# A change to a kernel

A Trainium2 kernel in raw Bass for eight cores. Each change is traced through the code before it is run; then its result is given, and at the end why.

## The inputs

From the reference program:

~~~python
D_MODEL = 1024
BATCH = 8
SEQ = 4096
DEPTH = 1
DA_HEADS = 4
DA_V_DIM = D_MODEL // (2 * DA_HEADS)
DA_HEAD_DIM = DA_V_DIM // 2
A_QK = DA_HEADS * 2 * DA_HEAD_DIM
A_V = DA_HEADS * DA_V_DIM
Q_BLOCK = 128
GLA_HEADS = 4
GLA_DV = D_MODEL // (2 * GLA_HEADS)
GLA_DK = GLA_DV // 2
B_QK = GLA_HEADS * GLA_DK
B_V = GLA_HEADS * GLA_DV
GLA_GATE_RANK = 16
GLA_TAU = 16.0
GLA_CHUNK = 64
RMS_EPS = 1e-6
SPLITS = (A_QK, A_QK, A_V, A_V,
          B_QK, B_QK, B_V, B_V, GLA_GATE_RANK,
          D_MODEL, D_MODEL)
D_IN = sum(SPLITS)
kernel_name = 'hybrid_diffattn_gla_gated_merge'
def setup_inputs(seed: int = 0) -> dict:
    key = jax.random.key(seed)
    ks = jax.random.split(key, 16)
    L = DEPTH
    nrm = jax.random.normal
    f32 = jnp.float32
    return {
        'x': nrm(ks[0], (BATCH, SEQ, D_MODEL), f32),
        'g_pre': 1.0 + 0.05 * nrm(ks[1], (L, D_MODEL), f32),
        'w_in': nrm(ks[2], (L, D_MODEL, D_IN), f32) * D_MODEL ** -0.5,
        'lam_q1': 0.1 * nrm(ks[3], (L, DA_HEAD_DIM), f32),
        'lam_k1': 0.1 * nrm(ks[4], (L, DA_HEAD_DIM), f32),
        'lam_q2': 0.1 * nrm(ks[5], (L, DA_HEAD_DIM), f32),
        'lam_k2': 0.1 * nrm(ks[6], (L, DA_HEAD_DIM), f32),
        'g_sub_a': 1.0 + 0.05 * nrm(ks[7], (L, DA_V_DIM), f32),
        'w_alpha': nrm(ks[8], (L, GLA_GATE_RANK, B_QK), f32) * GLA_GATE_RANK ** -0.5,
        'b_alpha': 0.1 * nrm(ks[9], (L, B_QK), f32),
        'g_sub_b': 1.0 + 0.05 * nrm(ks[10], (L, GLA_DV), f32),
        'w_up_a': nrm(ks[11], (L, A_V, D_MODEL), f32) * A_V ** -0.5,
        'w_up_b': nrm(ks[12], (L, B_V, D_MODEL), f32) * B_V ** -0.5,
        'w_out': nrm(ks[13], (L, D_MODEL, D_MODEL), f32) * D_MODEL ** -0.5,
        'g_post': 1.0 + 0.05 * nrm(ks[14], (L, D_MODEL), f32),
    }
~~~

## The kernel

This version passes the check below. Parts that the changes do not touch are left out, as marked.

~~~python
import math
from contextlib import ExitStack
import numpy as np
import ml_dtypes
import concourse.bass as bass
import concourse.mybir as mybir
from concourse.bass_utils import run_bass_kernel_spmd
F32 = mybir.dt.float32
BF16 = mybir.dt.bfloat16
AF = mybir.ActivationFunctionType
ALU = mybir.AluOpType
AX = mybir.AxisListType
S = 4096
D = 1024
T = 512
NT = S // T
LAST = NT - 1
DIN = 5648
EPS = 1e-6
LAM_INIT = 0.8 - 0.6 * math.exp(-0.3 * 0)
SLOPES = [2.0 ** (-8.0 * (h + 1) / 4) for h in range(4)]
# ... lines 22 to 27 stand in the diff
for _nm, _col in (("QA", C_QA), ("KA", C_KA)):
    for _p in range(2):
        PIECES[f"{_nm}{_p}"] = ("fm", _col + 256 * _p)
# ... lines 31 to 41 left out
PID = {nm: i for i, nm in enumerate(PIECES)}
QKV = ["QA0", "QA1", "KA0", "KA1", "VA0", "VA1"]
# ... lines 44 to 47 left out
def loads():
    seq = [(nm, 1) for nm in QKV[4:6] + QKV[0:4]] + [(nm, 0) for nm in Z_PIECES + G_PIECES]
    for t in range(1, NT):
        seq += [(nm, t - 1) for nm in E_FIRST] + [(nm, t) for nm in Z_PIECES] + [(nm, t - 1) for nm in E_PIECES]
        seq += [(nm, t) for nm in G_PIECES]
        if t < LAST:
            seq += [(nm, t + 1) for nm in QKV]
    seq += [(nm, LAST) for nm in E_FIRST + ["GA1", "GB1", "U0", "GA2", "GB2", "U1", "GA3", "GB3", "U2", "U3"] + [f"WO{i}" for i in range(4)]]
    return seq
LOADS = loads()
# ... lines 58 to 63 stand in the diff
    return {"QA": ("q", t, 2 * p + 1), "KA": ("k", t, 2 * p + 1), "VA": ("v", t, 3), "ZA": ("za", t, 3), "VB": ("vb", t, 3),
            "ZB": ("zb", t, 3), "QB": ("qkb", t, 2 * p + 1), "GA": ("ga", t, 2 * p + 1), "GB": ("gb", t, 2 * p + 1),
            "U": ("ub", t, 2 * p + 1), "WO": ("wo", t, 3, 1)}[nm[:-1]]
def convs_of(i):
    order = sorted(FIRST.values())
    n = 0
    for j in order:
        per = 2 if PIECES[LOADS[j][0]][0] == "fm" else 1
        if j == i:
            return [list(range(n + per * q, n + per * q + per)) for q in range(4)]
# ... lines 74 to 85 left out
MODEL_ENGINES = ("pe", "act", "dve", "pool", "sp")
LATENCY = {"pe": 0.144, "act": 0.025, "dve": 0.025, "pool": 0.07, "sp": 0.04}
# ... lines 88 to 97 left out
class ModelEngine:
    def __init__(self, model, name):
# ... lines 100 to 103 left out
        self.last = None
# ... lines 105 to 107 left out
    def wait_ge(self, *event):
        self.settle()
        self.need = max(self.need, self.model.time_of(event))
    def on(self, part, *event):
        part.need = max(part.need, self.model.time_of(event))
        return part
    def part(self, time):
        self.settle()
        self.last = Part(time, self.need)
        self.need = 0.0
        return self.last
    def settle(self):
        p = self.last
        if p is None:
            return
        self.last = None
        start = max(self.now, p.need + LATENCY[self.name])
        end = start + p.time
        self.now = end - 0.06
        if self.name == "pe":
            self.now, end = end, end + 0.166
        elif self.name == "sp":
            self.now = start + 0.43
            self.model.dma = max(self.model.dma, start + 1.0) + p.time
            end = self.model.dma + 0.9
        self.since = start
        for e in p.events:
            self.model.when[e] = end
    def matmul(self, out, lhsT, rhs, start, stop, skip_group_check=False):
        tiles = (128 // lhsT.shape[0]) * (128 // out.shape[0])
        switch = 0.095 if (tiles > 1) != self.tiled else 0.0
        self.tiled = tiles > 1
        return self.part(out.free_size() / 2400.0 / tiles + 0.0025 + switch)
    def transpose(self, out, in_, identity):
        return self.matmul(out, in_, identity, True, True)
    def activation(self, out, in_, func, scale=1.0, bias=0.0, accum_out=None):
# ... lines 144 to 147 left out
        return self.part(0.065 + 0.00104 * out.free_size() + load + staged + (0.09 if accum_out is not None else 0.0))
# ... lines 149 to 172 left out
    def dma_start(self, out, in_):
        return self.part(min(out.nbytes(), in_.nbytes()) / 250000.0)
class Model:
# ... lines 176 to 182 left out
    def inc(self, part, sem, *events, by=1):
        part.events += events
    def time_of(self, event):
        return self.when.get(event, 0.0)
# ... lines 187 to 193 left out
    def late(self, events):
        events = [e for n in events for e in ([n] if isinstance(n, tuple) else n())]
        return max([self.when.get(e, self.now("pe") + 50.0) + LATENCY["pe"] - self.now("pe") for e in events] + [0.0])
# ... lines 197 to 203 stand in the diff
    chains = []
    def chain_off(key, *steps):
        chains.append([key, list(steps), None])
    def advance(c):
        _, _, fn = c[1].pop(0)
        c[2] = None
        if not c[1]:
            chains.remove(c)
        fn()
    def is_due(c):
        e, needs, _ = c[1][0]
# ... lines 215 to 221 left out
        if c[2] is None:
            c[2] = t
        return now(e) <= t + SLACK or t > c[2] + PATIENCE
    def run_due():
        again = True
        while again:
            again = False
            for c in list(chains):
                if c in chains and is_due(c):
# ... lines 231 to 240 stand in the diff
                while len(c[1]) > left:
                    advance(c)
    idle = ["f0", "f1", "q0", "q1", "q2"]
# ... lines 244 to 248 left out
    def take():
        b = min(idle, key=bank_time)
        idle.remove(b)
        uses[b] += 1
        return b, uses[b] - 1
    def give(bn):
        idle.append(bn[0])
# ... lines 256 to 259 left out
    xs = {"loaded": 0, "limit": 1, "extra": False}
# ... lines 261 to 270 left out
    def x_load(done=None):
        if done is not None:
            del x_owner[done]
        while xs["loaded"] < min(len(XROWS), xs["limit"]):
            i = xs["loaded"]
            k = x_free(i)
            if k is None:
# ... lines 278 to 280 left out
            put("x_load", i, k, x_before.get(k))
            x_before[k] = i
            xs["loaded"] += 1
            g = XROWS[i]
            if XROWS.index(g) == i:
# ... lines 286 to 295 left out
    def x_take(g, again=False):
        i = XROWS.index(g)
        if again:
            i = XROWS.index(g, i + 1)
        assert i < xs["loaded"]
        return i
# ... lines 302 to 308 stand in the diff
    def stage_piece(i):
        nm = LOADS[i][0]
        parts = []
        for part in range(4):
            n = count["stage"]
            count["stage"] += 1
            put("stage_load", i, part, n)
            for half in range(2 if PIECES[nm][0] == "fm" else 1):
                parts.append(("conv", i, part, half, n))
# ... lines 318 to 324 stand in the diff
    def flush(keep):
        while len(pend) > keep:
            for p in pend.pop(0)[1]:
                run_part(p)
    def store(slot):
        put("w_store", owed.pop(slot)[1])
    def convert():
        while pend and mode["ahead"]:
            p = pend[0][1][0]
# ... lines 334 to 338 left out
            run_part(pend[0][1].pop(0))
            if not pend[0][1]:
                pend.pop(0)
    def tick():
        convert()
        if mode["calm"]:
            for slot in list(owed):
                owed[slot][0] += 1
                if owed[slot][0] > 3:
# ... lines 348 to 367 stand in the diff
        return i
    def weights_in(names):
        def events():
            i = ring["used"]
            res = []
            for j in range(i, i + len(names)):
                res += [("conv", c) for q in convs_of(j) for c in q] if FIRST[LOADS[j][0]] == j else [("w_load", j)]
# ... lines 375 to 382 stand in the diff
            def f():
                if lo == 0:
                    st["b"] = take()
                group(lo, hi, *st["b"])
                if hi == n:
# ... lines 388 to 397 left out
    def before(units, fn, *more):
        c, f0, needs, banks = units[0]
        return [(c, lambda: (fn(), f0()), [*needs, *more], banks)] + units[1:]
# ... lines 401 to 404 left out
    def rows_in(t):
        return [("hT", 4 * t + s) for s in range(4)]
    def fm_chain(key, t, jj, load_of, evict):
        return chain(8, lambda lo, hi, *b: put("fm", key, t, jj, load_of(), lo, hi, *b), evict, rows_in(t))
    def fm_piece(kind, t, nm, p, ev):
        st = {}
        units = []
        for jj in range(2):
            j = 2 * p + jj
            units += fm_chain((kind, t, j), t, jj, lambda: st["i"], lambda *b, j=j: put(ev, t, j, *b))
        return then(before(units, lambda: st.update(i=acquire(nm)), weights_in([nm])), release)
    def tm_row(kind, t, s, loads_of, ev):
        return chain(8, lambda lo, hi, *b: put("tm", (kind, t, s), t, s, *loads_of(), lo, hi, *b), lambda *b: put(ev, t, s, *b), [("hT", 4 * t + s)])
    def tm_chunk(kind, t, names, ev):
# ... lines 419 to 422 left out
        return then(before(units, lambda: st.update(i=[acquire(n) for n in names]), weights_in(names)), lambda: release(2))
# ... lines 424 to 435 left out
        put("a_tr", 4 * t + s, *once())
    def rows_done(t):
# ... lines 438 to 444 stand in the diff
    def bstep(c, needs, *args):
        return (c, lambda: put(*args, *once()), needs, 1)
    def u_glaproj(t):
        u_lr = chain(8, lambda lo, hi, *b: put("lr", t, lo, hi, *b), lambda *b: put("lr_out", t, *b), rows_in(t), cost=0.08)
# ... lines 449 to 451 left out
        alpha = before(alpha, lambda: finish("fin", t - 1, 1), *stored(1))
# ... lines 453 to 461 left out
        qku = fm_piece("qkb", t, "QB0", 0, "qkb_out") + fm_piece("qkb", t, "QB1", 1, "qkb_out")
        return u_lr, vbu[0:2] + alpha + vbu[2:] + zbu + before(qku, lambda: finish("decay", t), ("eblast", t))
    def core_units(t, k, scrap):
# ... lines 465 to 472 left out
        for s in range(4):
            core += [bstep(0.45 * k, [("khT", t, 1)], "g_at", t, s)]
            core += before([bstep(0.46 * k, [("ATs", t, s), ] + ([("stbf", t if s else t - 1, (s - 1) % 4)] if t + s else [])
# ... lines 476 to 482 left out
    def u_e(t):
        last = t == LAST
        order = []
        for p in range(4):
            st = {}
            gates = []
            own = last and p % 2 == 0
            for j in range(2):
                jj = 2 * p + j
                for nm in ("a", "b"):
                    u = fm_chain(("g" + nm, t, jj), t, j, lambda st=st, nm=nm: st[nm],
                                 lambda *b, nm=nm, jj=jj, own=own: put("gate_out", t, nm, jj, own, *b))
                    if j == 0:
                        u = before(u, lambda st=st, nm=nm, p=p: st.update({nm: acquire(f"G{nm.upper()}{p}")}), weights_in([nm]))
# ... lines 497 to 499 left out
            for j in range(2):
                jj = 2 * p + j
                for nm in ("a", "b"):
                    u = chain(4, lambda lo, hi, *b, st=st, nm=nm, jj=jj: put("up", nm, t, jj, st["u"], *b),
                              lambda *b, nm=nm, jj=jj, own=own: put("up_out", nm, t, jj, own, *b),
                              [("gaT", t, k) for k in range(4)] if nm == "a" else [("gbT", t, 3)])
                    if j == 0 and nm == "a":
                        u = before(u, lambda st=st, p=p: (heads_done(t), st.update(u=acquire(f"U{p}"))), weights_in("U"))
                    if nm == "b":
                        u = before(u, lambda: finish("ew", t, 3))
# ... lines 510 to 585 left out
    def pass_time(wait):
        first = None
        for c in chains:
            e, needs, _ = c[1][0]
            if all(n in model.when for n in needs):
                at = max([model.when[n] for n in needs] + [0.0])
                at = max(at + LATENCY["pe"], now("pe") + bank_late(1)) if e == "pe" else max(at, now(e))
                if first is None or at < first[0]:
                    first = (at, c)
        if pend and mode["ahead"]:
            p = pend[0][1][0]
            at = max(model.time_of(("staged", p[4])), now(conv_by(count["conv"]))) if p[0] == "conv" else 0.0
            if first is None or at < first[0]:
                first = (at, None)
        if first is None or first[0] >= now("pe") + wait:
            return False
        if first[1] is not None:
            advance(first[1])
        else:
            run_part(pend[0][1].pop(0))
            if not pend[0][1]:
                pend.pop(0)
        return True
    def run_stage(attend, segments):
        length = [sum(u[0] for u in attend) + 0.1, sum(u[0] for m, s in segments for u in m + s)]
        done = [0.0, 0.0]
        for main, side in segments:
            parts = [sum(u[0] for u in main), sum(u[0] for u in side)]
            gone = [0.0, 0.0]
            while main or side:
                ahead = done[1] / length[1] - done[0] / length[0]
                far = [gone[0] / max(parts[0], 0.1), 0.6 * gone[1] / max(parts[1], 0.1)]
                choice = [(max(-ahead, 0.0) * DRIFT, 0, attend)] if attend else []
                for k, units in ((0, main), (1, side)):
                    if units:
                        choice.append((max(ahead, 0.0) * DRIFT + max(far[k] - far[1 - k], 0.0) * SIDE if main and side else max(ahead, 0.0) * DRIFT,
                                       k + 1, units))
                def waits(c):
# ... lines 624 to 627 left out
                    if u[3] == 4 and all(units[0][3] for units in (main, side) if units):
                        first = now("pe") + wait + 0.45
                        wait += max(min(bank_late(5) + now("pe"), max(first, now("act")) + 0.75) - first - 0.2, 0.0)
# ... lines 631 to 647 left out
    def get(*names):
        for nm in names:
            st[nm] = acquire(nm)
    def pro_fm(kind, t, nm):
# ... lines 652 to 656 left out
        return units if t else before(units, lambda: get(nm), weights_in([nm]))
    def pro_qkv(t):
        rows = [tm_row("v", t, s, lambda: (st["VA0"], st["VA1"]), "v_out") for s in range(4)]
        q = pro_fm("q", t, "QA0") + pro_fm("q", t, "QA1")
        k = pro_fm("k", t, "KA0") + pro_fm("k", t, "KA1")
        if t == 0:
            rows[0] = before(rows[0], lambda: get("VA0", "VA1"), weights_in(["VA0", "VA1"]))
            return sum(rows, []) + q + k
        return then(sum(rows, []), lambda: release(2)) + then(q, lambda: release(2)) + then(k, lambda: release(2))
    mode["ahead"] = True
# ... lines 667 to 669 left out
    w_next()
    w_next()
    x_limit(4)
# ... lines 673 to 684 stand in the diff
    last_e = u_e(LAST)
    for t in range(NT):
# ... lines 687 to 695 stand in the diff
                def products(p):
                    sums = [("free", 1, 4 * p[0] + p[1] - 1)] if p[2] == 0 and p[0] + p[1] > 0 else []
                    sums += [("sz", "za", 0, 3)] if p[0] == 0 and p[1] > 1 else []
                    return 0.45, lambda: pv(*p), sums + [("P", *p, m) for m in range(2)], 0
                if prev:
                    attend.append(products(prev[0]))
                attend.append((0.85, lambda h=h, kb=kb: scores(t, h, kb), [("KT", kb // 4, h), ("QT", t, h)], 4))
                if prev:
                    attend[-1:] = then(attend[-1:], products(prev[1])[1])
                prev = [(t, h, kb), (t, h, kb + 1)]
        run_stage(attend, stage_units(t))
        if t == 0:
            put("constants", 2)
            x_limit(len(XROWS))
    pv(*prev[0])
    pv(*prev[1])
    mode["tail"] = True
    run_units(last_e[0][4:] + last_e[1] + u_f(LAST))
    for s in range(4):
# ... lines 715 to 721 stand in the diff
    def __init__(self, known):
        self.known = known
        self.value = {}
        self.count = {}
        self.sems = {}
    def inc(self, ins, sem, *events, by=1):
        ins.then_inc(self.sems[sem], by)
        self.count[sem] = self.count.get(sem, 0) + by
        for e in events:
            assert e not in self.value, e
            self.value[e] = (sem, self.count[sem])
# ... lines 733 to 736 left out
class Queue:
    def __init__(self, engine, counts):
        self.engine = engine
        self.counts = counts
        self.held = {}
    def wait_ge(self, *event):
        sem, value = self.counts.at(event)
        if self.held.get(sem, 0) < value:
            self.engine.wait_ge(self.counts.sems[sem], value)
            self.held[sem] = value
    def on(self, ins, *event):
        sem, value = self.counts.at(event)
        if self.held.get(sem, 0) < value:
            ins._wait_ge(self.counts.sems[sem], value)
            self.held[sem] = value
        return ins
def _build(known=None):
    nc = bass.Bass("TRN2", target_bir_lowering=False)
    def din(name, shape, dt=F32):
        return nc.dram_tensor(name, shape, dt, kind="ExternalInput").ap()
# ... lines 757 to 762 left out
    smalls_d = din("smalls", [128, 12])
# ... lines 764 to 771 left out
    wsc = nc.dram_tensor("wsc", [30, 128, PCOL], BF16).ap()
    counts = Counts(known)
    with ExitStack() as es:
# ... lines 775 to 778 left out
        KT = SB("KT", [128, 4, S], BF16)
        V = SB("V", [128, 4 * NT, 4, 130], BF16)
        wring = SB("wring", [128, NSLOT, PCOL], BF16)
# ... lines 782 to 785 left out
        hT = [SB(f"hT{i}", [128, 8, T], BF16) for i in range(2)]
        QT = [SB(f"QT{i}", [128, 4, T], BF16) for i in range(2)]
        yT = SB("yT", [128, 8, T], BF16)
        szB = yT[:, 0:4, :]
        khT = yT[:, 4:6, :]
# ... lines 791 to 800 left out
        PT = [SB(f"PT{i}", [128, 2, 512], BF16) for i in range(2)]
# ... lines 802 to 816 left out
        smalls = SB("smalls", [128, 12], F32)
# ... lines 818 to 838 left out
        wlr_st = ztmp[:, 256:512].rearrange("p (kc c) -> p kc c", kc=8)
        BANK = {n: PSM(n, [128, 512], F32) for n in ("q0", "q1", "q2", "f0", "f1", "oa0", "oa1", "oa2")}
        poa = [BANK[f"oa{i}"] for i in range(3)]
        tmpo_h = tmpo[:].rearrange("p (a m) c -> p a m c", m=2)
        V_rows = V[:].rearrange("p a b c -> p (a b c)")
        XBUF = ([xb[i][:] for i in range(3)] + [scr[:, 2 * i:2 * i + 2, :].rearrange("p a b -> p (a b)") for i in range(3)]
# ... lines 845 to 850 stand in the diff
        def z_buf(s):
            zp = 2 * ((s + 2) % 3)
            return scr[:, zp:zp + 2, :]
        for nm in ENGINE_SEMS + DMA_SEMS:
            counts.sems[nm] = es.enter_context(nc.semaphore(nm))
        block = es.enter_context(nc.Block())
        def bview(b):
# ... lines 858 to 869 stand in the diff
            if kind == "up":
                return dst, src, lams[:, 6 + part // 2:7 + part // 2]
            return dst, src, None
        def tensor_program(engine, C):
# ... lines 874 to 877 left out
            def weights(i, part):
                if FIRST[LOADS[i][0]] != i:
                    pe.wait_ge("w_load", i)
# ... lines 881 to 883 left out
            def fm(key, t, jj, i, lo, hi, b, n):
                if lo == 0:
                    bank_free(b, n)
                    for s in range(4):
                        pe.wait_ge("hT", 4 * t + s)
# ... lines 889 to 895 stand in the diff
            def tm(key, t, s, i0, i1, lo, hi, b, n):
                if lo == 0:
                    bank_free(b, n)
                    pe.wait_ge("hT", 4 * t + s)
                for k in range(lo, hi):
# ... lines 901 to 907 stand in the diff
                bank_free(b, n)
                j = jj % 2
                if nm == "b":
                    pe.wait_ge("gbT", t, 3)
                for k in range(4):
                    if nm == "a":
                        pe.wait_ge("gaT", t, k)
# ... lines 915 to 921 stand in the diff
                    bank_free(b, n)
                for k in range(lo, hi):
                    pe.wait_ge("yT", t, k)
# ... lines 925 to 931 stand in the diff
            def lr(t, lo, hi, b, n):
                if lo == 0:
                    bank_free(b, n)
                    pe.wait_ge("setup")
                    for s in range(4):
                        pe.wait_ge("hT", 4 * t + s)
                for k in range(lo, hi):
                    g, half = k % 4, k // 4
                    mm = engine.matmul(out=BANK[b][32 * g:32 * g + 32, :], lhsT=wlr[:, 2 * g + half, :], rhs=hT[t % 2][:, 2 * g + half, :],
                                       start=half == 0, stop=half == 1)
                if hi == 8:
                    inc(mm, "pe_group", ("full", b, n))
            def alpha(t, c, b, n):
                bank_free(b, n)
                pe.wait_ge("lrT", t)
                mm = engine.matmul(out=BANK[b][:, :], lhsT=walpha[:, c * 128:(c + 1) * 128], rhs=lrT, start=True, stop=True)
                inc(mm, "pe_group", ("full", b, n))
            def a_tr(g, b, n):
# ... lines 950 to 954 left out
                for kc in range(8):
                    mm = engine.transpose(out=v[:, kc, :], in_=hb[g % 2][:, kc * 128:(kc + 1) * 128], identity=ident[:])
                inc(mm, "pe_group", ("full", b, n), ("mm", "a_tr", g))
            def scores(t, h, kb, todo):
                for k, m, b, n in todo:
# ... lines 960 to 962 left out
                    pe.wait_ge("KT", k // 4, h)
                    pe.wait_ge("QT", t, h)
                    mm = engine.matmul(out=BANK[b][:, c0:512], lhsT=KT[64 * m:64 * m + 64, h, k * 128:(k + 1) * 128],
                                       rhs=QT[t % 2][64 * m:64 * m + 64, h, c0:512], start=True, stop=True)
                    if r < 0:
                        inc(mm, "pe_scores", ("full", b, n))
                for k, m, b, n in todo:
                    r = k - 4 * t
                    if r >= 0:
                        pe.wait_ge("const", 1)
                        mm = engine.matmul(out=BANK[b][:, 128 * r:128 * r + 128], lhsT=ident[:, :], rhs=negm[:, :], start=False, stop=True,
                                           skip_group_check=True)
                        inc(mm, "pe_scores", ("full", b, n))
# ... lines 976 to 982 stand in the diff
                        i = 2 * a + m
                        bank, lo = i // 3, (i % 3) * 130
                        if kb == 0 and i in (0, 4, 6) and 4 * t + h > 0:
                            pe.wait_ge("free", bank, 4 * t + h - 1)
                        mm = engine.matmul(out=poa[bank][:, lo:lo + 129], lhsT=PT[kb % 2][:, m, a * 128:(a + 1) * 128], rhs=V[:, kb, h, 0:129],
                                           start=kb == 0 and i in (0, 4, 6), stop=False, skip_group_check=True)
                        events = []
                        if r >= 1 and i == (2, 5, 7)[r - 1]:
                            events.append(("heads", t, h, r - 1))
                        if kb % 2 == 1 and i == 7:
                            events.append(("pv", t, h, kb))
                        if events:
                            inc(mm, "pe_heads", *events)
            def p4(t, h, b, n):
# ... lines 997 to 999 left out
                for a in range(4):
                    mm = engine.transpose(out=v[:, a, :], in_=gtA[h % 2][:, a, :], identity=ident[:])
                inc(mm, "pe_group", ("full", b, n))
            def g_khat(t, b, n):
# ... lines 1004 to 1006 left out
                for s in range(4):
                    for c in range(2):
                        mm = engine.transpose(out=v[:, c * 4 + s, :], in_=khT[:, c, s * 128:(s + 1) * 128], identity=ident[:])
                inc(mm, "pe_group", ("full", b, n))
            def g_at(t, s, b, n):
                bank_free(b, n)
                pe.wait_ge("khT", t, 1)
                for c in range(2):
                    mm = engine.matmul(out=BANK[b][:, c * 256:(c + 1) * 256], lhsT=ktT[:, c, s * 128:(s + 1) * 128],
                                       rhs=qtT[:, c, :, s * 128:(s + 1) * 128], start=True, stop=True)
                inc(mm, "pe_group", ("full", b, n))
            def g_o(t, s, b, n):
# ... lines 1019 to 1023 left out
                for hd in range(4):
                    c, hh = hd // 2, hd % 2
                    sl = slice(hd * 128, (hd + 1) * 128)
                    engine.matmul(out=BANK[b][:, sl], lhsT=qtT[:, c, hh, s * 128:(s + 1) * 128], rhs=stbf[:, c, :], start=True, stop=False)
                    pe.wait_ge("ATs", t, s)
                    mm = engine.matmul(out=BANK[b][:, sl], lhsT=ATs[:, hd, :], rhs=vb[:, s, sl], start=False, stop=True)
                inc(mm, "pe_group", ("full", b, n))
            def g_s(t, s, b, n):
                bank_free(b, n)
                pe.wait_ge("khat", t)
                for c in range(2):
                    for hh in range(2):
                        hd = 2 * c + hh
                        mm = engine.matmul(out=BANK[b][64 * hh:64 * hh + 64, c * 128:(c + 1) * 128], lhsT=khat[:, s, c, 64 * hh:64 * hh + 64],
                                           rhs=vb[:, s, hd * 128:(hd + 1) * 128], start=True, stop=True)
                inc(mm, "pe_group", ("full", b, n))
            def g_tr(t, s, b, n):
# ... lines 1041 to 1043 left out
                for hd in range(4):
                    mm = engine.transpose(out=v[:, hd, :], in_=gtB[:, hd, :], identity=ident[:])
                inc(mm, "pe_group", ("full", b, n))
# ... lines 1047 to 1049 left out
        def scalar_program(engine, C):
            act, inc = C.queue(engine), C.inc
            def setup():
                ins = act.on(engine.activation(out=lams[:, 2:4], in_=lams[:, 0:2], func=AF.Exp), "lam_sums")
                inc(ins, "act_out", ("lam_exps",))
            def conv(i, part, half, n_stage, n):
# ... lines 1056 to 1065 stand in the diff
                    act.wait_ge("const", 0)
                ins = act.on(engine.activation(out=dst, in_=src, func=AF.Copy, scale=0.5 if sc is None else sc), "staged", n_stage)
                inc(ins, "act_out", ("conv", n))
            def a_stat(g, i, k):
                if g >= 4:
                    act.wait_ge("mm", "a_tr", g - 2)
# ... lines 1072 to 1076 left out
            def a_tr(g, b, n):
                if g % 2 == 1:
                    ins = act.on(engine.activation(out=hT[g // 4 % 2][:, :, (g % 4) * 128:(g % 4 + 1) * 128], in_=bview(b), func=AF.Copy),
                                 "full", b, n)
                    inc(ins, "act_out", ("free", b, n), ("hT", g))
            def silu(kind, t, s, b, n):
# ... lines 1083 to 1088 left out
                ins = act.on(engine.activation(out=ztmp[:], in_=BANK[b][:, :], func=AF.Tanh, scale=0.5), "full", b, n)
# ... lines 1090 to 1094 left out
            def alpha(t, c, b, n):
# ... lines 1096 to 1100 left out
                ins = act.on(engine.activation(out=gl[c], in_=BANK[b][:, :], func=AF.Exp, scale=-1.0, bias=nbal[:, c:c + 1]), "full", b, n)
# ... lines 1102 to 1115 left out
            def gate_out(t, nm, jj, own, b, n):
                if own and jj >= 4 or not own and jj >= (6 if t == LAST else 2):
                    act.wait_ge("yT", t, jj - (4 if t == LAST else 2))
# ... lines 1119 to 1122 left out
                ins = act.on(engine.activation(out=gate_buf(nm, t, jj, own), in_=BANK[b][:, :], func=AF.Tanh, scale=0.5), "full", b, n)
                inc(ins, "act_out", ("free", b, n), ("gate", nm, t, jj))
            def wo_out(t, s, hh, b, n):
# ... lines 1126 to 1130 left out
                ins = act.on(engine.activation(out=junk[:, :], in_=BANK[b][:, :], func=AF.Square, accum_out=ssz[:, i:i + 1]), "full", b, n)
                inc(ins, "act_out", ("ssz", t, s, hh))
            def scores(t, h, kb, todo):
                for k, m, b, n in todo:
                    r = k - 4 * t
                    c0 = 0 if r < 0 else 128 * r
                    if (k, m) == (kb + 1, 0) and (t, h, kb) != (0, 0, 0):
                        act.wait_ge("pv", *((t, h, kb - 1) if kb else (t, h - 1, 4 * t + 3) if h else (t - 1, 3, 4 * t - 1)))
                    ins = act.on(engine.activation(out=PT[k % 2][:, m, c0:512], in_=BANK[b][:, c0:512], func=AF.Exp,
                                                   bias=SLOPES[h] * (128.0 * r - 129.0), scale=1.0), "full", b, n)
                    inc(ins, "act_exp", ("free", b, n), ("P", t, h, k, m))
            does = {"setup": setup, "conv": conv, "a_stat": a_stat, "a_tr": a_tr, "za_out": za_out, "zb_out": zb_out, "alpha": alpha,
                    "soft": soft, "decay": decay, "gate_out": gate_out, "wo_out": wo_out, "scores": scores}
            return does
# ... lines 1145 to 1152 stand in the diff
                inc(ins, "dve_out", ("ones", part))
            def setup():
                dve.wait_ge("const", 1)
# ... lines 1156 to 1165 left out
                engine.tensor_scalar(out=nbal[:], in0=smalls[:, 10:12], scalar1=-1.0, scalar2=None, op0=ALU.mult)
                for c, f in ((0, (1.0 - LAM_INIT) * 0.5), (1, 0.5)):
                    engine.tensor_scalar(out=lams[:, 6 + c:7 + c], in0=smalls[:, 8 + c:9 + c], scalar1=f, scalar2=None, op0=ALU.mult)
                engine.tensor_copy(out=walpha[:], in_=walpha_st)
                ins = engine.tensor_tensor(out=wlr[:], in0=wlr_st, in1=smalls[:, 0:8].unsqueeze(2).to_broadcast([128, 8, 32]), op=ALU.mult)
                inc(ins, "dve_out", ("setup",))
                ones(0)
            def conv(i, part, half, n_stage, n):
# ... lines 1174 to 1183 stand in the diff
                    dve.wait_ge("const", 0)
                    ins = engine.tensor_scalar(out=dst, in0=src, scalar1=sc, scalar2=1.0, op0=ALU.mult, op1=ALU.mult)
                inc(dve.on(ins, "staged", n_stage), "dve_out", ("conv", n))
# ... lines 1187 to 1190 left out
            def a_norm(g, i, k):
                if g >= 2:
                    dve.wait_ge("mm", "a_tr", g - 2)
# ... lines 1194 to 1197 left out
            def a_tr(g, b, n):
                if g % 2 == 0:
                    ins = dve.on(engine.tensor_copy(out=hT[g // 4 % 2][:, :, (g % 4) * 128:(g % 4 + 1) * 128], in_=bview(b)), "full", b, n)
                    inc(ins, "dve_out", ("free", b, n), ("hT", g))
            def q_out(t, j, b, n):
                ins = dve.on(engine.tensor_scalar(out=QT[t % 2][:, j, :], in0=BANK[b][:, :], scalar1=0.125, scalar2=None, op0=ALU.mult),
                             "full", b, n)
                inc(ins, "dve_out", ("free", b, n), ("QT", t, j))
            def k_out(t, j, b, n):
                ins = dve.on(engine.tensor_copy(out=KT[:, j, t * T:(t + 1) * T], in_=BANK[b][:, :]), "full", b, n)
                inc(ins, "dve_out", ("free", b, n), ("KT", t, j))
            def v_out(t, s, b, n):
# ... lines 1210 to 1212 left out
                ins = dve.on(engine.tensor_tensor(out=V[:, g, :, 0:128], in0=BANK[b][:, :].rearrange("p (h c) -> p h c", c=128),
                                                  in1=eft[:, :].unsqueeze(2).to_broadcast([128, 4, 128]), op=ALU.mult), "full", b, n)
                inc(ins, "dve_out", ("free", b, n), ("V", g))
            def silu(kind, dst, t, s, b, n):
                ins = dve.on(engine.scalar_tensor_tensor(out=dst[:, s, :], in0=ztmp[:], scalar=1.0, in1=BANK[b][:, :], op0=ALU.add,
# ... lines 1218 to 1225 left out
            def lr_out(t, b, n):
                ins = dve.on(engine.tensor_copy(out=lrT, in_=BANK[b][:, :]), "full", b, n)
# ... lines 1228 to 1241 left out
            def vb_out(t, s, b, n):
                ins = dve.on(engine.tensor_copy(out=vb[:, s, :], in_=BANK[b][:, :]), "full", b, n)
                inc(ins, "dve_out", ("free", b, n), ("vb", t, s))
            def qkb_out(t, j, b, n):
# ... lines 1246 to 1248 left out
                if j < 2:
                    for hh in range(2):
                        r = slice(64 * hh, 64 * hh + 64)
                        ins = dve.on(engine.scalar_tensor_tensor(out=qtT[r, c, hh, :], in0=BANK[b][r, :], scalar=0.125, in1=eb[c][r, :],
# ... lines 1253 to 1291 left out
            def g_ew1(t, s, scrap):
                sl = slice(s * 4, (s + 1) * 4)
                if scrap:
# ... lines 1295 to 1297 left out
                    ready = ("g_ew1", t, s)
                else:
                    ready = ("o_sums", s)
# ... lines 1301 to 1335 left out
            def evac(t, h, bank):
                n = 3 if bank < 2 else 2
                i0 = 3 * bank
                src = poa[bank][:, 0:n * 130].rearrange("p (i c) -> p i c", c=130)
# ... lines 1340 to 1342 left out
                for m in range(2):
                    first = (i0 + m) % 2
# ... lines 1345 to 1369 left out
        def pool_program(engine, C):
# ... lines 1371 to 1424 left out
            def up_out(nm, t, jj, own, b, n):
                if nm == "b":
# ... lines 1427 to 1429 left out
                    inc(ins, "pool_out", ("yT", t, jj))
# ... lines 1431 to 1461 left out
        def sync_program(engine, C):
            sp, inc = C.queue(engine), C.inc
            def constants(part):
                items = (((ident, ident_d), (smalls, smalls_d), (eft, ef_d)),
                         ((ztmp, w_alr), (lamv_st, lamv_d), (tri, tri_d), (negm, negm_d), (rmask, rmask_d)), ((gpost, gpost_d),))[part]
                for n, (dst, src) in enumerate(items):
                    ins = engine.dma_start(out=dst if dst is lamv_st else dst[:], in_=src)
                    inc(ins, f"const{part}", *([("const", part)] if n == len(items) - 1 else []), by=16)
            def x_load(i, k, before):
                g = XROWS[i]
                if before is None and k == 7:
                    sp.wait_ge("conv", NCONV - 1)
                    sp.wait_ge("conv", NCONV - 2)
                ins = engine.dma_start(out=XBUF[k], in_=x[g * 128:(g + 1) * 128, :])
                if before is not None:
                    sp.on(ins, "x_done", before)
                inc(ins, f"x{k}", ("x", i), by=16)
            def stage_load(i, part, n):
                nm = LOADS[i][0]
                kind, place = PIECES[nm][0:2]
                dst = STG[n % NSTG]
                if n >= NSTG:
                    for c in stage_readers[n - NSTG]:
                        sp.wait_ge("conv", c)
                if kind == "fm":
                    src = w_in[part * 256:(part + 1) * 256, place:place + 256].rearrange("(k p) c -> p k c", p=128)
                    dst = dst.rearrange("p (k c) -> p k c", k=2)
                elif kind == "tm":
                    kc = 4 * PIECES[nm][2] + part
                    src = w_in[kc * 128:(kc + 1) * 128, place:place + 512]
                elif kind == "up":
                    w, k2 = (w_up_a, w_up_b)[part // 2], part % 2
                    src = w[k2 * 256:(k2 + 1) * 256, place * 256:(place + 1) * 256].rearrange("(k p) c -> p k c", p=128)
                    dst = dst.rearrange("p (k c) -> p k c", k=2)
                else:
                    kc, hh = 2 * place + part // 2, part % 2
                    src = w_out[kc * 128:(kc + 1) * 128, hh * 512:(hh + 1) * 512]
                inc(engine.dma_start(out=dst, in_=src), f"stg{n % NSTG}", ("staged", n), by=16)
# ... lines 1500 to 1512 stand in the diff
                inc(ins, f"out{s % 3}", ("out", t, s), by=16)
            stage_readers = {}
            def conv(i, part, half, n_stage, n):
                stage_readers.setdefault(n_stage, []).append(n)
            def ends():
                for s in range(1, 4):
                    sp.wait_ge("out", LAST, s)
            does = {"conv": conv, "ends": ends, "constants": constants, "x_load": x_load, "stage_load": stage_load, "w_store": w_store, "w_load": w_load, "fin": fin}
# ... lines 1521 to 1537 left out
def _host_consts():
# ... lines 1539 to 1543 left out
    rmask = np.ones((128, 512), np.float32)
# ... lines 1545 to 1553 left out
def kernel(x, g_pre, w_in, lam_q1, lam_k1, lam_q2, lam_k2, g_sub_a, w_alpha, b_alpha, g_sub_b, w_up_a, w_up_b, w_out, g_post):
# ... lines 1555 to 1559 left out
    smalls = np.zeros((128, 12), f)
    smalls[:, 0:8] = np.asarray(g_pre, f)[0].reshape(8, 128).T
    smalls[:, 8] = np.asarray(g_sub_a, f)[0]
    smalls[:, 9] = np.asarray(g_sub_b, f)[0]
    smalls[:, 10:12] = np.asarray(b_alpha, f)[0].reshape(2, 128).T
# ... lines 1565 to 1569 left out
    shared = {
# ... lines 1571 to 1575 left out
        "smalls": smalls,
# ... lines 1577 to 1584 left out
~~~

## The check

Each version is built for the chip and then run in the instruction-level simulator with its race detector on. The run must end, and the outputs must be finite and agree with the reference within bounds. A version can fail by a data race, a semaphore race, a deadlock, NaN or inf, wrong values, a read of memory that it has not written, or a refusal by the build. The simulator fills memory that was never written with NaN and refuses most reads of bytes that still belong to an earlier tile.

## Change 1, to the kernel above

~~~diff
--- before.py
+++ after.py
@@ -22,6 +22,7 @@
 C_QA, C_KA, C_VA, C_ZA, C_QB, C_KB, C_VB, C_ZB, C_LR, C_GA, C_GB = 0, 512, 1024, 1536, 2048, 2304, 2560, 3072, 3584, 3600, 4624
 NEG = -30000.0
 NSLOT = 7
+NEXTRA = 4
 NSTG = 16
 PCOL = 2048
 PIECES = {}
@@ -58,6 +59,20 @@
 FIRST = {}
 for _i, (_nm, _t) in enumerate(LOADS):
     FIRST.setdefault(_nm, _i)
+def slots():
+    end = LOADS.index((QKV[4], 2))
+    ready = list(range(NSLOT + NEXTRA))
+    last = {}
+    slot, prev = [], []
+    for i in range(len(LOADS)):
+        s = next(s for s in ready if s < NSLOT or i < end)
+        ready.remove(s)
+        slot.append(s)
+        prev.append(last.get(s))
+        last[s] = i
+        ready.append(s)
+    return slot, prev
+SLOT, PREV = slots()
 def last_group(i):
     nm, t = LOADS[i]
     p = int(nm[-1])
@@ -197,7 +212,7 @@
 def schedule(model):
     plan = []
     now = model.now
-    mode = {"calm": False, "ahead": False, "tail": False, "opening": False}
+    mode = {"calm": False, "ahead": False, "tail": False, "first": True}
     def put(*step):
         plan.append(step)
         model.run(*step)
@@ -231,10 +246,8 @@
                     advance(c)
                     again = True
         convert()
-        while mode["opening"] and ring["loaded"] < NSLOT and len(pend) < 4:
-            w_next()
-            if ring["loaded"] == 6:
-                x_limit(8)
+        if not mode["first"]:
+            fill()
     def finish(*key, left=0):
         for c in list(chains):
             if c[0] == key:
@@ -302,7 +315,7 @@
     def x_limit(n):
         xs["limit"] = n
         x_load()
-    ring = {"loaded": 0, "used": 0}
+    ring = {"loaded": 0, "used": 0, "released": 0}
     pend = []
     owed = {}
     count = {"stage": 0, "conv": 0}
@@ -318,7 +331,7 @@
         return parts + [("owe", i)]
     def run_part(p):
         if p[0] == "owe":
-            owed[p[1] % NSLOT] = [0, p[1]]
+            owed[SLOT[p[1]]] = [0, p[1]]
         else:
             put(*p, count["conv"])
             count["conv"] += 1
@@ -348,20 +361,27 @@
                     store(slot)
     def w_next():
         i = ring["loaded"]
-        if i >= len(LOADS):
-            flush(0)
-            return
-        if i % NSLOT in owed:
-            store(i % NSLOT)
+        if SLOT[i] in owed:
+            store(SLOT[i])
         if FIRST[LOADS[i][0]] == i:
             flush(3)
             pend.append((i, stage_piece(i)))
         else:
             put("w_load", i)
         ring["loaded"] += 1
+        if ring["loaded"] == 6:
+            x_limit(8)
+    def fill():
+        while ring["loaded"] < len(LOADS):
+            i = ring["loaded"]
+            if PREV[i] is not None and PREV[i] >= ring["released"] or FIRST[LOADS[i][0]] == i and len(pend) > 3:
+                return
+            w_next()
     def acquire(nm):
         i = ring["used"]
-        assert LOADS[i][0] == nm and i < ring["loaded"], nm
+        while ring["loaded"] <= i:
+            w_next()
+        assert LOADS[i][0] == nm, nm
         while pend and pend[0][0] <= i:
             flush(len(pend) - 1)
         ring["used"] += 1
@@ -375,8 +395,8 @@
             return res
         return events
     def release(n=1):
-        for _ in range(n):
-            w_next()
+        ring["released"] += n
+        fill()
     def chain(n, group, evict, needs, more=(), cost=0.26):
         st = {}
         def part(lo, hi):
@@ -438,7 +458,7 @@
         for s in range(4):
             finish("row", t, s)
     def u_qkv(t):
-        return (before(fm_piece("q", t, "QA0", 0, "q_out"), lambda: rows_done(t)) + fm_piece("q", t, "QA1", 1, "q_out") + fm_piece("k", t, "KA0", 0, "k_out")
+        return (before(fm_piece("q", t, "QA0", 0, "q_out"), lambda: (rows_done(t), put("ones", 1) if t == 2 else None)) + fm_piece("q", t, "QA1", 1, "q_out") + fm_piece("k", t, "KA0", 0, "k_out")
                 + fm_piece("k", t, "KA1", 1, "k_out") + tm_chunk("v", t, QKV[4:6], "v_out"))
     def step(c, *args):
         return (c, lambda: put(*args), (), 0)
@@ -673,12 +693,8 @@
     w_next()
     put("constants", 1)
     chain_off(("setup",), ("dve", [("const", 1)], lambda: put("setup")))
-    mode["opening"] = True
+    mode["first"] = False
     run_stage([], [(pro_qkv(0), [])])
-    while ring["loaded"] < NSLOT:
-        w_next()
-    x_limit(8)
-    mode["opening"] = False
     finish("setup")
     mode["calm"] = True
     prev = []
@@ -687,9 +703,9 @@
         if t == 2:
             xs["extra"] = True
         if t == 3:
-            put("ones", 1)
+            put("ones", 2)
         if t == 7:
-            put("ones", 2)
+            put("ones", 3)
         attend = []
         for h in range(4):
             for kb in range(0, 4 * t + 4, 2):
@@ -715,7 +731,7 @@
         finish("fin", LAST, s)
     put("ends")
     return plan
-DMA_SEMS = ([f"stg{i}" for i in range(NSTG)] + [f"w_store{i}" for i in range(NSLOT)] + [f"w_load{i}" for i in range(NSLOT)]
+DMA_SEMS = ([f"stg{i}" for i in range(NSTG)] + [f"w_store{i}" for i in range(NSLOT + NEXTRA)] + [f"w_load{i}" for i in range(NSLOT + NEXTRA)]
             + [f"const{i}" for i in range(3)] + [f"x{i}" for i in range(8)] + [f"out{i}" for i in range(3)])
 ENGINE_SEMS = ["pe_group", "pe_scores", "pe_heads", "act_exp", "act_out", "dve_out", "pool_out"]
 class Counts:
@@ -845,6 +861,22 @@
                 + [tmpo[:].rearrange("p a b -> p (a b)"), V_rows[:, 28 * 520:28 * 520 + 2048].bitcast(F32)])
         STG = ([KT[:, i // 2, 2048 + (i % 2) * 1024:2048 + (i % 2 + 1) * 1024].bitcast(F32) for i in range(8)]
                + [V_rows[:, 16 * 520 + i * 1024:16 * 520 + (i + 1) * 1024].bitcast(F32) for i in range(8)])
+        V_ring = V_rows[:, 8 * 520:8 * 520 + 2 * PCOL]
+        def weight(i, c, n):
+            s = SLOT[i]
+            if s < NSLOT:
+                return wring[:, s, c:c + n]
+            if s < NSLOT + 2:
+                return KT[:, 2 * (s - NSLOT) + c // 1024, 1024 + c % 1024:1024 + c % 1024 + n]
+            return V_ring[:, (s - NSLOT - 2) * PCOL + c:(s - NSLOT - 2) * PCOL + c + n]
+        def weight_dma(i):
+            s = SLOT[i]
+            kept = wsc[PID[LOADS[i][0]]]
+            if s < NSLOT:
+                return kept, wring[:, s, :]
+            if s < NSLOT + 2:
+                return kept.rearrange("p (a b) -> p a b", a=2), KT[:, 2 * (s - NSLOT):2 * (s - NSLOT) + 2, 1024:2048]
+            return kept, V_ring[:, (s - NSLOT - 2) * PCOL:(s - NSLOT - 1) * PCOL]
         def gate_buf(nm, t, jj, own):
             src = hT[(t + 1) % 2][:].rearrange("p a b -> p (a b)").bitcast(F32).rearrange("p (a b) -> p a b", a=4) if own else scr
             return src[:, (0 if nm == "a" else 2) + jj % 2, :]
@@ -858,12 +890,11 @@
             return BANK[b][:, :].bitcast(BF16).rearrange("p (k c) -> p k c", c=128)
         def conv_io(i, part, half, n_stage):
             kind = PIECES[LOADS[i][0]][0]
-            base = wring[:, i % NSLOT, :]
             src = STG[n_stage % NSTG]
             if kind == "fm":
                 kc = 2 * part + half
-                return base[:, kc * 256:(kc + 1) * 256], src[:, half * 256:(half + 1) * 256], smalls[:, kc:kc + 1]
-            dst = base[:, part * 512:(part + 1) * 512]
+                return weight(i, kc * 256, 256), src[:, half * 256:(half + 1) * 256], smalls[:, kc:kc + 1]
+            dst = weight(i, part * 512, 512)
             if kind == "tm":
                 kc = 4 * PIECES[LOADS[i][0]][2] + part
                 return dst, src, smalls[:, kc:kc + 1]
@@ -889,7 +920,7 @@
                 for k in range(lo, hi):
                     weights(i, k // 2)
                     c = k * 256 + jj * 128
-                    mm = engine.matmul(out=BANK[b][:, :], lhsT=wring[:, i % NSLOT, c:c + 128], rhs=hT[t % 2][:, k, :], start=k == 0,
+                    mm = engine.matmul(out=BANK[b][:, :], lhsT=weight(i, c, 128), rhs=hT[t % 2][:, k, :], start=k == 0,
                                        stop=k == 7)
                 if hi == 8:
                     inc(mm, "pe_group", ("full", b, n), ("mm",) + key)
@@ -901,7 +932,7 @@
                     i, kk = (i0, i1)[k // 4], k % 4
                     weights(i, kk)
                     mm = engine.matmul(out=BANK[b][:, :], lhsT=hT[t % 2][:, k, s * 128:(s + 1) * 128],
-                                       rhs=wring[:, i % NSLOT, kk * 512:(kk + 1) * 512], start=k == 0, stop=k == 7)
+                                       rhs=weight(i, kk * 512, 512), start=k == 0, stop=k == 7)
                 if hi == 8:
                     inc(mm, "pe_group", ("full", b, n), ("mm",) + key)
             def up(nm, t, jj, i, b, n):
@@ -915,7 +946,7 @@
                     weights(i, (0 if nm == "a" else 2) + k // 2)
                     c = (0 if nm == "a" else 1024) + k * 256 + j * 128
                     src = gaT[t % 2] if nm == "a" else gbT
-                    mm = engine.matmul(out=BANK[b][:, :], lhsT=wring[:, i % NSLOT, c:c + 128], rhs=src[:, k, :], start=k == 0, stop=k == 3)
+                    mm = engine.matmul(out=BANK[b][:, :], lhsT=weight(i, c, 128), rhs=src[:, k, :], start=k == 0, stop=k == 3)
                 inc(mm, "pe_group", ("full", b, n), ("mm", "u" + nm, t, jj))
             def wo(t, s, hh, i4, lo, hi, b, n):
                 if lo == 0:
@@ -925,7 +956,7 @@
                     i = i4[k // 2]
                     weights(i, (k % 2) * 2 + hh)
                     c = (k % 2) * 1024 + hh * 512
-                    mm = engine.matmul(out=BANK[b][:, :], lhsT=yT[:, k, s * 128:(s + 1) * 128], rhs=wring[:, i % NSLOT, c:c + 512],
+                    mm = engine.matmul(out=BANK[b][:, :], lhsT=yT[:, k, s * 128:(s + 1) * 128], rhs=weight(i, c, 512),
                                        start=k == 0, stop=k == 7)
                 if hi == 8:
                     inc(mm, "pe_group", ("full", b, n), ("mm", "wo", t, s, hh))
@@ -976,7 +1007,7 @@
             def pv(t, h, kb):
                 r = kb - 4 * t
                 pe.wait_ge("V", kb)
-                pe.wait_ge("ones", 0 if kb < 16 else 1 if kb < 28 else 2)
+                pe.wait_ge("ones", 0 if kb < 8 else 1 if kb < 16 else 2 if kb < 28 else 3)
                 for m in range(2):
                     pe.wait_ge("P", t, h, kb, m)
                     for a in range(max(r, 0), 4):
@@ -1056,10 +1087,10 @@
                 if conv_by(n) != "act":
                     return
                 dst, src, sc = conv_io(i, part, half, n_stage)
-                if i >= NSLOT:
-                    act.wait_ge("mm", *last_group(i - NSLOT))
-                    if FIRST[LOADS[i - NSLOT][0]] == i - NSLOT:
-                        act.wait_ge("w_store", i - NSLOT)
+                if PREV[i] is not None:
+                    act.wait_ge("mm", *last_group(PREV[i]))
+                    if FIRST[LOADS[PREV[i]][0]] == PREV[i]:
+                        act.wait_ge("w_store", PREV[i])
                 if PIECES[LOADS[i][0]][0] == "up":
                     act.wait_ge("setup")
                 elif sc is not None:
@@ -1145,8 +1176,14 @@
         def vector_program(engine, C):
             dve, inc = C.queue(engine), C.inc
             def ones(part):
-                lo, hi = ((0, 16), (16, 28), (28, 32))[part]
+                lo, hi = ((0, 8), (8, 16), (16, 28), (28, 32))[part]
                 if part == 1:
+                    for s in range(NSLOT, NSLOT + NEXTRA):
+                        for i in [i for i in range(len(LOADS)) if SLOT[i] == s]:
+                            dve.wait_ge("mm", *last_group(i))
+                            if FIRST[LOADS[i][0]] == i:
+                                dve.wait_ge("w_store", i)
+                if part == 2:
                     dve.wait_ge("conv", NCONV - 1)
                 for hd in range(4):
                     ins = engine.tensor_copy(out=V[:, lo:hi, hd, 128], in_=eft[:, hd:hd + 1].to_broadcast([128, hi - lo]))
@@ -1174,10 +1211,10 @@
                 if conv_by(n) != "dve":
                     return
                 dst, src, sc = conv_io(i, part, half, n_stage)
-                if i >= NSLOT:
-                    dve.wait_ge("mm", *last_group(i - NSLOT))
-                    if FIRST[LOADS[i - NSLOT][0]] == i - NSLOT:
-                        dve.wait_ge("w_store", i - NSLOT)
+                if PREV[i] is not None:
+                    dve.wait_ge("mm", *last_group(PREV[i]))
+                    if FIRST[LOADS[PREV[i]][0]] == PREV[i]:
+                        dve.wait_ge("w_store", PREV[i])
                 if sc is None:
                     ins = engine.tensor_scalar(out=dst, in0=src, scalar1=0.5, scalar2=None, op0=ALU.mult)
                 else:
@@ -1500,13 +1537,15 @@
             def w_store(i):
                 for c in convs_of(i)[3][-1:] + [convs_of(i)[3][-1] - 1]:
                     sp.wait_ge("conv", c)
-                inc(engine.dma_start(out=wsc[PID[LOADS[i][0]]], in_=wring[:, i % NSLOT, :]), f"w_store{i % NSLOT}", ("w_store", i), by=16)
+                kept, ring = weight_dma(i)
+                inc(engine.dma_start(out=kept, in_=ring), f"w_store{SLOT[i]}", ("w_store", i), by=16)
             def w_load(i):
-                if FIRST[LOADS[i - NSLOT][0]] == i - NSLOT:
-                    sp.wait_ge("w_store", i - NSLOT)
+                kept, ring = weight_dma(i)
+                if FIRST[LOADS[PREV[i]][0]] == PREV[i]:
+                    sp.wait_ge("w_store", PREV[i])
                 sp.wait_ge("w_store", FIRST[LOADS[i][0]])
-                ins = sp.on(engine.dma_start(out=wring[:, i % NSLOT, :], in_=wsc[PID[LOADS[i][0]]]), "mm", *last_group(i - NSLOT))
-                inc(ins, f"w_load{i % NSLOT}", ("w_load", i), by=16)
+                ins = sp.on(engine.dma_start(out=ring, in_=kept), "mm", *last_group(PREV[i]))
+                inc(ins, f"w_load{SLOT[i]}", ("w_load", i), by=16)
             def fin(t, s, i, k):
                 g = 4 * t + s
                 ins = sp.on(engine.dma_start(out=out[g * 128:(g + 1) * 128, :], in_=z_buf(s).rearrange("p a b -> p (a b)")), "fin", t, s)
~~~

### Trace

1. The hunks, in order.
   - `NEXTRA = 4` gives 11 slots. `slots()` builds `SLOT` and `PREV`.
   - `mode` loses "opening" and gains "first". `run_due` calls `fill()`.
   - `ring` gains "released". `owed` is keyed by `SLOT`. `w_next`, `acquire` and `release` are rewritten, and `fill` is new.
   - `u_qkv` puts `("ones", 1)` at t == 2; later parts are renumbered 2 and 3.
   - DMA semaphores grow by four w_store and four w_load.
   - `weight` and `weight_dma` place slots 7, 8 in KT columns 1024:2048 and slots 9, 10 in V rows from 8*520.
   - `fm`, `tm`, `up`, `wo`, `conv_io` and `w_store` use these helpers.
   - `pv` and `ones` have four parts; `ones(1)` waits on every user of the extra slots.
   - The two `conv`s and `w_load` wait on `PREV[i]` in place of `i - NSLOT`.

2. Geometry of the extra slots. `PCOL` is 2048. Slot 7 is KT[:, 0:2, 1024:2048] and slot 8 is KT[:, 2:4, 1024:2048], each 2 x 1024 elements. Slots 9 and 10 cover V_rows elements 4160 to 8256, below 16*520 = 8320, so they stop inside V groups 8 to 15. `STG` begins at KT column 2048 and V element 8320, so there is no overlap. A 256, 512 or 128 column slice never straddles 1024 in `weight`, since every c used is a multiple of its width. Bounds are sound.

3. Which loads get which slot? `slots()` takes the first of `ready` that passes and appends it again. While `i < end` every slot passes, so the order is plain rotation: slot = i mod 11. Trips: i = 0 gives slot 0, PREV None; i = 10 gives slot 10; i = 11 gives slot 0, PREV 0. From i = end on, only slots 0 to 6 pass.

4. The index `end` needs the lengths of lists whose definitions are left out, but printed lines fix them. `wsc` has 30 pieces. The tail of `loads()` lists GA1..3, GB1..3, U0..3 and WO0..3 (14) after `E_FIRST`, and `u_e` acquires GA and GB for p = 0..3, so `E_FIRST` is GA0, GB0: 2 entries. A tile uses 16 such pieces, so `E_PIECES` has 14. QKV has 6, so Z and G together have 30 - 6 - 16 = 8 (ZA, VB, ZB, QB, two each).
   - Opening: 6 + 8 = 14, indices 0 to 13.
   - t = 1: 2 + 14 + 8 = 24, indices 14 to 37.
   - Then QKV for tile 2 in the order QA0, QA1, KA0, KA1, VA0, VA1: indices 38 to 43.
   So `end = LOADS.index((QKV[4], 2))` is the index of VA0, 42, not 38.

5. Slots for tile 2: 38 mod 11 = 5 (QA0), 39 gives 6 (QA1), 40 gives 7 (KA0), 41 gives 8 (KA1). VA0 at 42 is held to the first seven. The K weights of tile 2 therefore live in KT[:, :, 1024:2048], while `k_out(2, j)` writes `KT[:, j, 1024:1536]`. Question: what orders the two?

6. The guard is `ones(1)`. It loops over s = 7..10 and over every i with `SLOT[i] == s`, doing `dve.wait_ge("mm", *last_group(i))`. For s = 7 the list is 7, 18, 29, 40; for s = 8 it is 8, 19, 30, 41. `last_group(40)` is ("k", 2, 1) and `last_group(41)` is ("k", 2, 3). These events are raised in `fm` by `inc(mm, "pe_group", ("full", b, n), ("mm",) + key)` when the fourth K group of tile 2 ends. So VectorE stops until PE has finished all K groups of tile 2.

7. Where does `ones(1)` sit in the plan? `u_qkv(2)` wraps the first unit: `before(fm_piece("q", t, "QA0", ...), lambda: (rows_done(t), put("ones", 1) if t == 2 else None))`. `before` runs the lambda, then the original first function. So the plan has `ones 1` ahead of `fm ("q", 2, 0)`, and therefore ahead of `q_out(2, 0..3)` and `k_out(2, 0..3)`. The per-engine dispatch is left out, but the printed engine functions emit one step each, and the wait is on VectorE's own instruction stream. The Trainium skill's PSUM page calls VectorE's queue strict FIFO, so a later `q_out` does not overtake it.

8. Can PE reach ("k", 2, 3) without VectorE? It needs q groups 0 to 3 and k groups 0 to 3, eight groups, each with a bank from `take()`. `idle` holds five: f0, f1, q0, q1, q2. The frees for these groups come from `q_out` and `k_out`, both VectorE: `inc(ins, "dve_out", ("free", b, n), ("QT", t, j))`. With VectorE stopped in `ones(1)`, none of the eight banks comes back. After at most five groups, fewer if score tiles hold banks, the next group reuses one and stands at `bank_free(b, n)`. Its body is left out, yet the ("free", b, n) events exist for it, and `n` is the use count. PE waits for VectorE, and VectorE for PE: a closed cycle.

9. Could score traffic break the cycle? Scores are freed by ScalarE, which keeps running, but those frees return only banks that scores took. Four q banks plus four k banks remain more than five. PE is also one in-order stream, so no other group gets round the blocked one.

10. Does the planner notice? `Model.time_of` returns 0.0 for an event not yet run, so scheduling finishes. The wait value comes from `known` through `counts.at`, whose body is left out; `wait_ge` on a future count is emitted as an ordinary wait. Nothing printed refuses it.

11. Remaining places. `w_load` never meets `PREV` None: indices 0 to 10 are first uses and are staged. `conv` guards None. `fill` stops on `PREV[i] >= released`; `acquire` forces the load when needed. The V users of slots 9 and 10 are indices up to 32, all finished before tile 2's projections. `pv` boundaries 8, 16 and 28 match `ones`. The overwrite of KA0 by `k_out(2, 0)` is not reached, since `k_out` stands behind the blocked `ones(1)`.

12. Weighing. The cutoff admits KA0 and KA1 of tile 2 to slots 7 and 8, and `ones(1)` then waits for groups that need VectorE evictions queued behind it. That cycle holds on every schedule and comes before any wrong byte could be read. The forecast is a hang during the tile 1 stage, when tile 2's projections begin.

Verdict before the run: it deadlocks (chance of passing: 6 in 100).

### Result

The version deadlocked.

~~~text
DeadlockException: Deadlock detected!
simulate(): machine quiescent with 8 timeline(s) still parked — deadlock:
  Core 0: DVE waits for PE, PE waits for DVE.
  Core 0: DVE is stuck at I-15563 (EventSemaphore, just after kernel.py:1338): pe_group (Sem100) is 151 and must be >= 156. PE I-1855 (Matmult, kernel.py:923) would add 1, but comes 9 instructions after I-1846, where PE is stuck; 616 more instructions would add to it.
  Core 0: PE is stuck at I-1846 (EventSemaphore, just before kernel.py:923): dve_out (Sem105) is 330 and must be >= 332. DVE I-15571 (TensorCopy, kernel.py:1189) would add 1, but comes 8 instructions after I-15563, where DVE is stuck; 910 more instructions would add to it.
  Core 0: SP is stuck at I-17849 (DMACopy, kernel.py:1547): pe_group (Sem100) is 151 and must be >= 166. PE I-1855 (Matmult, kernel.py:923) would add 1, but comes 9 instructions after I-1846, where PE is stuck; 616 more instructions would add to it.
  Core 0: ACT is stuck at I-13332 (EventSemaphore, just before kernel.py:1154): dve_out (Sem105) is 330 and must be >= 354. DVE I-15571 (TensorCopy, kernel.py:1189) would add 1, but comes 8 instructions after I-15563, where DVE is stuck; 910 more instructions would add to it.
  Core 0: PL is stuck at I-16986 (TensorTensor, kernel.py:1445): dve_out (Sem105) is 330 and must be >= 336. DVE I-15571 (TensorCopy, kernel.py:1189) would add 1, but comes 8 instructions after I-15563, where DVE is stuck; 910 more instructions would add to it.
~~~

## Trying a fix

Steps 4 to 9 of the trace found this fault. DVE, needing pe_group 156 against 151, is held in `ones(1)`; PE, needing dve_out 332 against 330, is held before a `fm` matmul. `end` at VA0 puts KA0 and KA1 in slots 7 and 8. The cutoff must fall before tile 2's first projection, QA0.

~~~diff
--- before.py
+++ after.py
@@ -61,5 +61,5 @@
     FIRST.setdefault(_nm, _i)
 def slots():
-    end = LOADS.index((QKV[4], 2))
+    end = LOADS.index((QKV[0], 2))
     ready = list(range(NSLOT + NEXTRA))
     last = {}
~~~

With `end` at 38, slots 7 to 10 end with loads 29 to 32, acquired before QA0 of tile 2, so `ones(1)` waits only for groups planned ahead of it and still precedes every `k_out` and `v_out` into those bytes. Loads 40 onward get `PREV` equal to i - 7, as in the old ring. The risk is a store of loads 29 to 31 that SP reaches too late, or a race this deadlock hid; several pieces lie between, so both seem small. Chance of passing: 88 in 100.

The patched version passed the check.

The run confirms that moving `end` to QA0 removes the circular wait and that the tile 2 writes then pass the race check; the patched version was not run on a chip. It cures the fault and adds no new wait, but it moves slot reuse: loads 40 and 41 now wait on loads 33 and 34 in place of 29 and 30. It gives up slots 7 and 8 for KA0 and KA1 of tile 2. The try's "must fall before tile 2's first projection" is stricter than needed: QA0 and QA1 take slots 5 and 6 by rotation either way, so an `end` at KA0, index 40, would give the same slots. The forecast's "loads 29 to 31" rests on the left-out split of `Z_PIECES` and `G_PIECES`, so load 32 may be stored too.

## Why change 1 failed

A lent buffer may have no borrower that needs work queued behind the wait that ends the loan. Here `ones(1)` stands ahead of all of tile 2's projection evictions, so a cutoff at QA0, with which `QKV` begins, is enough. Before the change every piece of `LOADS`, once converted, lay in `wring`, so no projection read its weights from bytes of KT or V. A chip would hang too (not run): the code itself makes the waits circular, and the Trainium skill's PSUM page calls VectorE's queue strict FIFO.

The trace in hindsight. The forecast was right, by the true cause. Steps 4 to 8 decided it. Two details are false but change nothing. Step 6 has both events raised when the fourth K group ends, though `("k", 2, 1)` comes with the second. Step 9 says that ScalarE keeps running, while the message shows ACT stuck too. Steps 7 and 8 rested on left-out lines (the dispatch, `bank_free`); the result settles that VectorE and TensorE wait on each other, though it does not name the awaited bank. The first wait that blocks needs `("k", 2, 1)`, six groups in; step 8's eight also covers the later wait for `("k", 2, 3)`.

The overlap of steps 5 and 11, KA0's weights in KT where `k_out(2, 0)` writes, was guarded by `ones(1)`, whose waits for the K groups also closed the cycle. The patched version lacks it, since KA0 of tile 2 is kept to `wring`.

To carry over. When a change lends a buffer until some phase starts, compute the cutoff index from the real order of the list, and check that any wait for the last borrower does not stand, on an in-order engine, ahead of work which that borrower needs.
